# A change to a kernel

A Trainium2 kernel in Tile. Each change is traced through the code before it is run; then its result is given, and at the end why.

## The inputs

From the reference program:

~~~python
D_MODEL = 1024
BATCH = 1
SEQ = 1024
DEPTH = 1
GRID_W = 64
CTX_LEN = 256
MIX_WIDTH = D_MODEL
HY_WIDTH = MIX_WIDTH // 2
RET_WIDTH = MIX_WIDTH - HY_WIDTH
RET_HEADS = 8
RET_HEAD_DIM = RET_WIDTH // RET_HEADS
RET_CHUNK = 128
HY_ORDER = 2
HY_PROJ = (HY_ORDER + 1) * HY_WIDTH
IN_COLS = HY_PROJ + 4 * RET_WIDTH
SHORT_CONV_W = 3
HY_BANDS = 16
HY_EMB = 1 + 2 * HY_BANDS
HY_FILT_HID = 64
HY_DECAY_TARGET = 1e-2
HY_FAST_PCT = 0.3
HY_SLOW_PCT = 1.5
D_FF = 4 * D_MODEL
ROPE_BASE = 10000.0
ROPE_PAIRS_AXIS = RET_HEAD_DIM // 4
NORM_EPS = 1e-6
kernel_name = "hymba_hyena_retnet_dit_block"
F32 = jnp.float32
_drawn_inputs = setup_inputs
def setup_inputs(seed: int = 0) -> dict:
    key = jax.random.key(seed)
    ks = jax.random.split(key, 28)
    def nrm(k, shape, scale):
        return scale * jax.random.normal(k, shape, F32)
    g0 = 1.0 - 2.0 ** (-5.0 - np.arange(RET_HEADS))
    logit0 = jnp.asarray(np.log(g0) - np.log1p(-g0), dtype=F32)
    return {
        "x": nrm(ks[0], (BATCH, SEQ, D_MODEL), 1.0),
        "c": nrm(ks[1], (BATCH, D_MODEL), 1.0),
        "ctx": nrm(ks[2], (BATCH, CTX_LEN, D_MODEL), 1.0),
        "c_ctx": nrm(ks[3], (D_MODEL,), 1.0),
        "w_ada": nrm(ks[4], (DEPTH, D_MODEL, 6 * D_MODEL), 0.2 * D_MODEL ** -0.5),
        "b_ada": nrm(ks[5], (DEPTH, 6 * D_MODEL), 0.02),
        "norm1_g": 1.0 + nrm(ks[6], (DEPTH, D_MODEL), 0.02),
        "w_in": nrm(ks[7], (DEPTH, D_MODEL, IN_COLS), D_MODEL ** -0.5),
        "hy_conv_w": nrm(ks[8], (DEPTH, SHORT_CONV_W, HY_PROJ), SHORT_CONV_W ** -0.5),
        "hy_conv_b": nrm(ks[9], (DEPTH, HY_PROJ), 0.02),
        "hy_f_w1": nrm(ks[10], (DEPTH, HY_EMB, HY_FILT_HID), HY_EMB ** -0.5),
        "hy_f_b1": nrm(ks[11], (DEPTH, HY_FILT_HID), 0.02),
        "hy_f_freq1": 1.0 + nrm(ks[12], (DEPTH, HY_FILT_HID), 0.02),
        "hy_f_w2": nrm(ks[13], (DEPTH, HY_FILT_HID, HY_FILT_HID), HY_FILT_HID ** -0.5),
        "hy_f_b2": nrm(ks[14], (DEPTH, HY_FILT_HID), 0.02),
        "hy_f_freq2": 1.0 + nrm(ks[15], (DEPTH, HY_FILT_HID), 0.02),
        "hy_f_w3": nrm(ks[16], (DEPTH, HY_FILT_HID, 2 * HY_WIDTH), HY_FILT_HID ** -0.5),
        "hy_bias": nrm(ks[17], (DEPTH, HY_WIDTH), 0.5),
        "ret_decay_logit": logit0[None, None, :] + nrm(ks[18], (DEPTH, 2, RET_HEADS), 0.1),
        "ret_gn_g": 1.0 + nrm(ks[19], (DEPTH, RET_WIDTH), 0.02),
        "w_out": nrm(ks[20], (DEPTH, MIX_WIDTH, D_MODEL), MIX_WIDTH ** -0.5),
        "norm2_g": 1.0 + nrm(ks[21], (DEPTH, D_MODEL), 0.02),
        "w_mlp1": nrm(ks[22], (DEPTH, D_MODEL, D_FF), D_MODEL ** -0.5),
        "w_mlp2": nrm(ks[23], (DEPTH, D_FF, D_MODEL), D_FF ** -0.5),
        "norm_f_g": 1.0 + nrm(ks[24], (D_MODEL,), 0.02),
    }
def setup_inputs(seed=0):
    import zlib
    import numpy as np
    out = dict(_drawn_inputs(seed))
    spreads = {}
    factors = {'ctx': 3.018,
     'c_ctx': 8.0,
     'norm1_g': 8.0,
     'hy_conv_b': 8.0,
     'hy_f_w1': 8.0,
     'hy_f_b1': 8.0,
     'hy_f_freq1': 8.0,
     'hy_f_w2': 8.0,
     'hy_f_b2': 8.0,
     'hy_f_freq2': 8.0,
     'hy_f_w3': 8.0,
     'ret_gn_g': 64.0,
     'norm2_g': 36.99,
     'norm_f_g': 7.914}
    for name, (base, spread) in spreads.items():
        noise = np.random.default_rng([zlib.crc32(name.encode()), seed]).standard_normal(out[name].shape)
        drawn = base * np.exp(spread * noise) if base else spread * noise
        out[name] = __import__('jax').numpy.asarray(drawn.astype(out[name].dtype))
    for name, factor in factors.items():
        out[name] = (out[name] * factor).astype(out[name].dtype)
    return out
~~~

## The kernel

This version passes the check below. Parts that the changes do not touch are left out, as marked.

~~~python
import math
from contextlib import ExitStack
import numpy as np
import concourse.bass as bass
import concourse.tile as tile
from concourse import mybir
from concourse._compat import with_exitstack
F32 = mybir.dt.float32
F32R = mybir.dt.float32r
AF = mybir.ActivationFunctionType
ALU = mybir.AluOpType
AX = mybir.AxisListType
PSUM = bass.MemoryType.PSUM
P = 128
D = 1024
T = 1024
CT = 256
KC = D // P
HY = 512
RW = 512
NH = 8
HD = 64
NCH = T // P
# ... lines 24 to 28 left out
QC, KCOL, VC, GC = 1536, 2048, 2560, 3072
# ... lines 30 to 33 left out
def shape_constants():
    f32 = np.float32
    c = {}
    t = (np.arange(T, dtype=f32) * f32(1.0 / f32(T - 1)))[:, None]
    t[-1] = 1.0
    w = (f32(2.0 * math.pi / T) * np.arange(T, dtype=f32))[:, None]
    bands = np.linspace(1e-4, 15, 16, dtype=f32)[None, :]
    ang = (bands * w).astype(np.float64)
    z = np.concatenate([t, np.cos(ang), -np.sin(ang)], axis=-1).astype(f32)
    zt = np.ascontiguousarray(z.T)
    c["zT"] = np.concatenate([zt[:, :512], zt[:, 512:]], axis=0)
    c["deltas"] = np.abs(np.linspace(math.log(1e-2) / 1.5, math.log(1e-2) / 0.3, HY, dtype=f32))
    c["negt"] = np.ascontiguousarray((-t[:, 0]).reshape(NCH, P).T)
# ... lines 47 to 50 left out
    for r in range(1, 8):
        ang = 2 * np.pi * ((p[:, None] * (16 * m[None, :] + r)) % 2048) / 2048.0
        C, S = np.cos(ang), np.sin(ang)
        fwd[r] = np.stack([C, S, -S, 0 * S], 1)
        inv[r] = np.stack([-S.T, C.T, S.T, 0 * S], 1) * 2.0 ** -10
# ... lines 56 to 64 left out
    g = np.zeros((P, 4, P))
    g[:64, 0] = np.cos(a0).T
    g[64:, 1] = np.cos(a8).T
    g[:64, 2] = -np.sin(a0).T
    g[64:, 3] = -np.sin(a8).T
    g[0, 0] = 0.5
    g[0, 2] = 0.5 * (-1.0) ** p
    inv[0] = g * 2.0 ** -10
    c["dft_f"], c["dft_i"] = fwd, inv
    rows = T // 64
    r_, col = np.meshgrid(np.arange(rows, dtype=f32), np.arange(64, dtype=f32), indexing="ij")
    iv = (f32(10000.0) ** (-np.arange(16, dtype=f32) / f32(16))).astype(f32)
# ... lines 77 to 84 stand in the diff
    c["posc"] = np.stack([127 - p, p, 255 - p, 127 - p, p, 128 + p], 1).astype(f32)
    c["posr"] = np.concatenate([np.tile(m + 1.0, (64, 1)), np.tile(128.0 - m, (64, 1))], 0).astype(f32)
    c["ident"] = np.eye(P, dtype=f32)
    return c
# ... lines 89 to 95 stand in the diff
    f = v["ret_decay_logit"].dtype
    head = [v["c"].reshape(KC, P).T, v["c_ctx"].reshape(KC, P).T]
    head += [np.tile(v[n].reshape(64, 1), (2, 1)) for n in ("hy_f_b1", "hy_f_freq1", "hy_f_b2", "hy_f_freq2")]
    a["head"] = np.concatenate(head + [k["negt"]], axis=1)
    a["rates"] = np.concatenate([np.broadcast_to(v["ret_decay_logit"].reshape(1, 16), (P, 16)), k["posc"]], axis=1)
    lay = np.zeros((P, HY + 2 * P), f)
    lay[0:66, 0:HY] = k["zT"]
    for j in range(2):
        lay[33 * j:33 * j + 33, HY + 64 * j:HY + 64 * j + 64] = v["hy_f_w1"][0]
        lay[64 * j:64 * j + 64, HY + P + 64 * j:HY + P + 64 * j + 64] = v["hy_f_w2"][0]
    a["filt1"] = lay
    a["filt2"] = np.concatenate([np.broadcast_to(k["deltas"][None], (P, HY)), np.tile(v["hy_f_w3"][0], (2, 1))], axis=1)
# ... lines 108 to 114 stand in the diff
    return {n: np.ascontiguousarray(m) for n, m in a.items()}
@with_exitstack
def tile_hymba_block(ctx: ExitStack, tc: tile.TileContext, I: dict, out: bass.AP, dbg=None, stop=99):
    nc = tc.nc
    V, A, G, PE, SP = nc.vector, nc.scalar, nc.gpsimd, nc.tensor, nc.sync
    dbg = dbg or (lambda name, ap: None)
    def bc(ap, k, shape):
        return ap.unsqueeze(k).broadcast_to(shape)
    es_open = {}
    def opool(key, bufs=1, **kw):
        st = ExitStack()
        es_open[key] = st
# ... lines 127 to 129 left out
    const = ctx.enter_context(tc.tile_pool(name="const", bufs=1))
# ... lines 131 to 141 left out
    def ps_aux(name):
        return psB.tile([P, 512], F32, tag="aux", name=name)
    def ps_cv(name):
        return psB.tile([P, 512], F32, tag="cv", name=name)
    def mm3(o, lh, ll, rh, rl, first, last, **kw):
        PE.matmul(o, lhsT=lh, rhs=rh, start=first, stop=False, **kw)
        PE.matmul(o, lhsT=lh, rhs=rl, start=False, stop=False, **kw)
        PE.matmul(o, lhsT=ll, rhs=rh, start=False, stop=last, **kw)
    def urgent():
        return tc.high_priority(offset=6000)
    wpool = opool("wpool", side="right")
    def slab(src, nm, dst=None):
        shape = list(src.shape)
        hs = shape[1] // 2
        if dst:
            wh, wl = dst
# ... lines 158 to 160 left out
        for h in range(2):
            ks = slice(hs * h, hs * h + hs)
            raw = wpool.tile([P, hs, shape[2]], F32, tag="wraw", name=f"wr_{nm}{h}")
            SP.dma_start(raw, src[:, ks])
            A.copy(wh[:, ks], raw)
            V.tensor_tensor(wl[:, ks], raw, wh[:, ks].bitcast(F32), op=ALU.subtract)
        return wh, wl
    cols = []
    for hh in range(2):
        cols += [("k", hh, KCOL + 256 * hh), ("v", hh, VC + 256 * hh)]
    for hv in range(2):
        cols += [("x1", hv, X1C + 256 * hv), ("vh", hv, VHC + 256 * hv), ("x0", hv, X0C + 256 * hv)]
    cols += [("g", 0, GC), ("g", 1, GC + 256), ("q", 0, QC), ("q", 1, QC + 256)]
    order = [((kind, j), I["w_in"][col // 256]) for kind, j, col in cols]
    order += [(("o", dh), I["w_out"][dh]) for dh in range(2)]
    slabs = {}
    nxt = [0]
    def prefetch(n=1):
        for _ in range(n):
            if nxt[0] < len(order):
                key, src = order[nxt[0]]
                with urgent() if nxt[0] > 1 else ExitStack():
# ... lines 183 to 186 left out
    eo_d = [tc.dram_tile([P, 2, HY], F32, name=f"eo_d{c}") for c in range(NCH)]
    ones = const.tile([P, P], F32, name="ones")
    cols = const.tile([P, 2 * P], F32, name="cols")
    colsA, ident = cols[:, 0:P], cols[:, P:2 * P]
# ... lines 191 to 196 left out
    SP.dma_start(head, I["head"])
    colsB, negt = head[:, 16:20], head[:, 20:28]
    filt1 = filt.tile([P, 2 * HY], F32, tag="eab", bufs=1, name="filt1")[:, 0:HY + 2 * P]
    SP.dma_start(filt1, I["filt1"])
    zT, fw1, fw2 = filt1[0:66, 0:HY], filt1[0:66, HY:HY + P], filt1[:, HY + P:]
    w1src = I["w_ada"].rearrange("(k p) n -> p k n", p=P)
    wada, xrow = [], []
    def load_x(i):
        xr = start.tile([P, D], F32, tag="xrow", bufs=4, name=f"xr{i}")
        SP.dma_start(xr, I["x"][i * P:(i + 1) * P] if i < 8 else I["ctx"][(i - 8) * P:(i - 7) * P])
        xrow.append(xr)
    for i in range(4):
        load_x(i)
        if i == 0:
            SP.dma_start(cols, I["cols"])
    filt2 = filt.tile([P, 3 * HY], F32, name="filt2")
    delt, fw3 = filt2[:, 0:HY], filt2[:, HY:]
    for k in range(KC):
# ... lines 215 to 218 left out
        if k == 1:
            SP.dma_start(filt2, I["filt2"])
# ... lines 221 to 223 left out
    ropes = ropep.tile([P, 2, NCH, HD], F32, name="ropes")
    SP.dma_start(ropes, I["rope"])
    rates = const.tile([P, 22], F32, name="rates")
    SP.dma_start(rates, I["rates"])
    lz, posc = rates[:, 0:16], rates[:, 16:22]
    def rsqrt_small(dst, var, n, pool, nm, root=True):
# ... lines 230 to 236 left out
        V.tensor_tensor(t, y, y, op=ALU.mult)
        V.scalar_tensor_tensor(t, t, -0.5, var, op0=ALU.mult, op1=ALU.mult)
        V.scalar_tensor_tensor(dst, t, 1.5, y, op0=ALU.add, op1=ALU.mult)
    cs = const.tile([P, KC, 4], F32, name="cs")
# ... lines 241 to 279 left out
    def sin_layer(ps, bcol, fcol, nm):
        arg = filt.tile([P, HY], F32, tag="sarg", name=f"sarg{nm}")
        V.tensor_scalar(arg, ps, colsB[:, bcol:bcol + 1], colsB[:, fcol:fcol + 1], op0=ALU.add, op1=ALU.mult)
        kt = filt.tile([P, HY], F32, tag="skt", bufs=2, name=f"skt{nm}")
        V.tensor_scalar(kt, arg, 1.0 / TWO_PI, MAGIC, op0=ALU.mult, op1=ALU.add)
        V.tensor_scalar(kt, kt, MAGIC, None, op0=ALU.subtract)
# ... lines 286 to 292 left out
    PE.matmul(pf, lhsT=fw1, rhs=zT, start=True, stop=True)
    hT1 = sin_layer(pf, 0, 1, "1")
    pf = ps_cv("pf2")
    PE.matmul(pf, lhsT=fw2, rhs=hT1, start=True, stop=True)
# ... lines 297 to 302 left out
        V.tensor_tensor(st_[other], hT2[own], st_[own].bitcast(F32), op=ALU.subtract)
# ... lines 304 to 311 left out
        V.tensor_tensor(fl_, fs, fh_.bitcast(F32), op=ALU.subtract)
# ... lines 313 to 339 left out
    pt = ps_aux("ptM")
    for j in range(4):
# ... lines 342 to 346 left out
        for i in range(4):
            jj = 4 * j + i
            PE.transpose(pt[:, 4 * jj:4 * jj + 4], mrow[:, i * P:(i + 1) * P], ident[0:4, 0:4])
    ptv = pt[:, 0:64].rearrange("p (j s) -> p j s", s=4)
    V.tensor_tensor(mod1, ptv[:, :, 0:2], bc(colsA[:, BA:BA + 16], 2, [P, 16, 2]), op=ALU.add)
# ... lines 352 to 354 left out
    V.scalar_tensor_tensor(A1, mod1[:, 8:16, :], 1.0, bc(colsA[:, N1:N1 + 8], 2, [P, 8, 2]), op0=ALU.add, op1=ALU.mult)
    dbg("mod1", mod1)
    def norm1_mod(gi, i0, n, k, src):
        nt = n * P
        sc = 0 if gi < 2 else 1
# ... lines 360 to 363 left out
        A.activation(dh, src[:, 0:nt], AF.Identity, bias=B1[:, k, sc:sc + 1], scale=A1[:, k, sc:sc + 1])
        y0 = start.tile([P, 512], F32, tag="y0", bufs=2, name=f"y0{gi}_{k}")
        V.tensor_scalar(y0[:, 0:nt], src[:, 0:nt], A1[:, k, sc:sc + 1], B1[:, k, sc:sc + 1],
                        op0=ALU.mult, op1=ALU.add)
        V.tensor_tensor(dl, y0[:, 0:nt], dh.bitcast(F32), op=ALU.subtract)
    for k in range(KC):
        norm1_mod(0, 0, 4, k, xh0[k])
    sacc = filt.tile([P, HY], F32, tag="sarg", name="sacc")
    def filter_rows(c):
        half, off = c // 4, (c % 4) * P
        own = slice(64 * half, 64 * half + 64)
        dec = filt.tile([P, HY], F32, tag="skt", bufs=2, name=f"dec{c}")
        A.activation(dec, delt, AF.Exp, scale=negt[:, c:c + 1])
        eo = filt.tile([P, 2, HY], F32, tag="eo", bufs=2, name=f"eo{c}")
        for j, (fh_, fl_) in enumerate(fws):
            pe_ = ps_cv(f"peo{c}_{j}")
            PE.matmul(pe_, lhsT=hs2[half][:, off:off + P], rhs=fh_, start=True, stop=False)
            PE.matmul(pe_, lhsT=hs2[half][own, off:off + P], rhs=fl_[own], start=False, stop=True)
# ... lines 382 to 393 left out
    for k in range(KC):
# ... lines 395 to 399 left out
    for k in range(KC):
        norm1_mod(2, 8, 2, k, norm1_T(2, 8, 2, k))
    prefetch()
    for k in range(KC):
# ... lines 404 to 406 left out
    wk = const.tile([P, NH, 2], F32, name="wk")
    wkc = const.tile([P, 2, NH, 2], F32, name="wkc")
    lgd = const.tile([P, NH], F32, name="lgd")
    dcol = const.tile([P, NH], F32, name="dcol")
    le = const.tile([P, 16], F32, name="le")
    A.activation(le, lz, AF.Abs)
    A.activation(le, le, AF.Exp, scale=-1.0)
    ls = const.tile([P, 16], F32, name="ls")
    V.tensor_scalar(ls, le, 2.0, None, op0=ALU.add)
    V.reciprocal(ls, ls)
    V.tensor_tensor(ls, ls, le, op=ALU.mult)
    ls2 = const.tile([P, 16], F32, name="ls2")
    V.tensor_tensor(ls2, ls, ls, op=ALU.mult)
# ... lines 420 to 422 left out
        V.tensor_tensor(lp, lp, ls2, op=ALU.mult)
        V.tensor_scalar(lp, lp, 1.0 / d, None, op0=ALU.add)
    V.tensor_tensor(lp, lp, ls, op=ALU.mult)
    V.tensor_scalar(lz, lz, 0.0, None, op0=ALU.min)
    V.scalar_tensor_tensor(lg, lp, -2.0, lz, op0=ALU.mult, op1=ALU.add)
    for dr in range(2):
        A.activation(wk[:, :, dr], lg[:, 8 * dr:8 * dr + 8], AF.Exp, scale=posc[:, dr:dr + 1])
        for j in range(2):
            A.activation(wkc[:, j, :, dr], lg[:, 8 * dr:8 * dr + 8], AF.Exp, scale=posc[:, 2 + 2 * dr + j:3 + 2 * dr + j])
        V.tensor_copy(lgd[64 * dr:64 * dr + 64], lg[64 * dr:64 * dr + 64, 8 * dr:8 * dr + 8])
    V.tensor_scalar(wk, wk, 0.125, None, op0=ALU.mult)
    V.tensor_scalar(wkc, wkc, 0.125, None, op0=ALU.mult)
    A.activation(dcol, lgd, AF.Exp, scale=128.0)
    pr = ps_cv("prinv")
    for b in range(4):
        PE.matmul(pr[:, 2 * b:2 * b + 2], lhsT=sacc[:, b * P:(b + 1) * P], rhs=ones[:, 0:2], start=True, stop=True)
    rinv = const.tile([P, 4], F32, name="rinv")
    V.tensor_scalar(rinv, pr[:, 0:8:2], 1e-6, None, op0=ALU.add)
# ... lines 441 to 448 left out
    def token_major(key, nm):
        wh, wl = slabs.pop(key)
        for g in range(2):
            ps = ps_mm(f"{nm}{g}")
            pv = ps.rearrange("p b (j n) -> p (b j) n", n=256)
            for j in range(4):
                n = 4 * g + j
                for k in range(KC):
                    mm3(pv[:, j], hxh[k][:, n * P:(n + 1) * P], hxl[k][:, n * P:(n + 1) * P],
                        wh[:, k], wl[:, k], k == 0, k == KC - 1)
            yield g, pv
    def feature_major(key, nm):
        wh, wl = slabs.pop(key)
        for b in range(2):
            ps = ps_mm(f"{nm}{b}")
            for k in range(KC):
                for h in range(2):
                    mm3(ps[:, h], wh[:, k, b * P:(b + 1) * P], wl[:, k, b * P:(b + 1) * P],
                        hxh[k][:, h * 512:(h + 1) * 512], hxl[k][:, h * 512:(h + 1) * 512], k == 0, k == KC - 1)
            yield b, ps.rearrange("p a n -> p (a n)")
    def context(wh, wl, nm):
        ps = ps_aux(nm)
        pv = ps.rearrange("p (j n) -> p j n", n=256)
        for j in range(2):
            for k in range(KC):
# ... lines 474 to 493 stand in the diff
        SP.dma_start(c[:, 0:nb], I[which][r, :, 0:nb])
        return c
    def butterflies(pool, spool, v, n, nm):
        def stt(o, a, c, b, op1):
            V.scalar_tensor_tensor(o, a, c, b, op0=ALU.mult, op1=op1)
        def tt(o, a, b, op):
            V.tensor_tensor(o, a, b, op=op)
        def raw(r):
            return pool.tile([P, 2, n], F32, tag="uraw", bufs=2, name=f"ur{nm}_{r}")
        add, sub = ALU.add, ALU.subtract
        a = pool.tile([P, 4, n], F32, tag="bfa", name=f"bfa{nm}")
# ... lines 505 to 507 left out
        s = spool.tile([P, 2, n], F32, tag="bfs", bufs=2, name=f"bfs{nm}")
# ... lines 509 to 517 left out
        t = spool.tile([P, 2, n], F32, tag="bfs", bufs=2, name=f"bft{nm}")
# ... lines 519 to 559 left out
    def dft_re(o, c, u, r):
        PE.matmul(o, lhsT=c[:, 0], rhs=u[:, 0], start=True, stop=False)
        PE.matmul(o, lhsT=c[:, 1], rhs=u[:, 1], start=False, stop=True)
    def dft_im(o, c, u, r):
        PE.matmul(o, lhsT=c[:, 2], rhs=u[:, 0], start=True, stop=False)
        PE.matmul(o, lhsT=c[:, 3 if r == 0 else 0], rhs=u[:, 1], start=False, stop=True)
    kf_d = [[tc.dram_tile([P, 3, 256], F32, name=f"kf_d{hv}_{r}") for r in range(8)] for hv in range(2)]
    kfp = opool("kfp", side="right")
    for hv in range(2):
        for part in range(2):
            v = kfp.tile([P, NCH, 256], F32, tag="kv", name=f"kv{hv}_{part}")
            for c in range(NCH):
                SP.dma_start(v[:, c], eo_d[c][:, part, hv * 256:(hv + 1) * 256])
            for r, u in butterflies(kfp, kfp, v, 256, f"k{hv}{part}"):
                cst = dft_const(kfp, "dft_f", r, f"k{hv}{part}{r}")
# ... lines 575 to 577 left out
                if r == 0 and part == 0:
                    PE.matmul(px[:, 256:512], lhsT=cst[:, 2], rhs=u[:, 0], start=True, stop=True)
                A.copy(ko, px[:, 0:256])
# ... lines 581 to 583 left out
                if r == 0 and part == 0:
                    k2 = kfp.tile([P, 256], F32, tag="ko", bufs=2, name=f"k2{hv}")
                    A.copy(k2, px[:, 0:256])
                    A.copy(k2[0:1], px[0:1, 256:512])
# ... lines 588 to 593 left out
    def modulation():
# ... lines 595 to 597 left out
        for k in range(KC):
            wa = adp.tile([P, 512], F32, tag="adaw", bufs=3, name=f"adaw{i}_{k}")
            SP.dma_start(wa, w1src[:, k, 2048 + i * 512:2048 + (i + 1) * 512])
            if k == 0:
                V.tensor_scalar(ac, wa, cs[:, 0, 0:1], None, op0=ALU.mult)
            else:
                V.scalar_tensor_tensor(ac, wa, cs[:, k, 0:1], ac, op0=ALU.mult, op1=ALU.add)
        pt = ps_aux(f"pada{i}")
        for j in range(4):
            PE.matmul(pt[:, 2 * j:2 * j + 2], lhsT=ac[:, j * P:(j + 1) * P], rhs=ones[:, 0:2], start=True, stop=True)
        V.tensor_tensor(mod2[:, 4 * i:4 * i + 4], pt[:, 0:8:2], colsA[:, BA + 16 + 4 * i:BA + 20 + 4 * i], op=ALU.add)
# ... lines 609 to 611 left out
    posr, posd = pos[:, 0], pos[:, 1:4]
    SP.dma_start(posr, I["posr"])
    SP.dma_start(posd, I["posd"])
    tab = stp.tile([P, 2, NH, P], F32, tag="Tt", name="tab")
    wqT, msk = tab[:, 0], tab[:, 1]
    with tc.high_priority(offset=-6000):
        for h in range(NH):
            A.activation(wqT[:, h], posr, AF.Exp, scale=lgd[:, h:h + 1])
# ... lines 620 to 628 left out
    for hh in range(2):
        hs = slice(4 * hh, 4 * hh + 4)
        kr = kvp.tile([P, NCH, 256], F32, tag="kr", name=f"kr{hh}")
        wcur = slabs["k", hh]
        for g, ps in token_major(("k", hh), f"pk{hh}"):
            with urgent():
                for m in range(2):
                    n0 = 4 * g + 2 * m
                    rope(kr[:, n0:n0 + 2], ps[:, 2 * m:2 * m + 2], ropes, n0, kvp, f"k{hh}")
            for m in range(2):
                n0 = 4 * g + 2 * m
                pt = ps_aux(f"pkT{hh}_{n0}")
# ... lines 641 to 644 left out
                kt = kvp.tile([P, 2, 256], F32, tag="kt", name=f"kt{hh}_{n0}")
                A.copy(kt.rearrange("p j n -> p (j n)"), pt)
                SP.dma_start(kT_d[hh][n0:n0 + 2].rearrange("j p n -> p j n"), kt)
        pc = context(*wcur, f"pck{hh}")
# ... lines 649 to 656 left out
        for g, ps in token_major(("v", hh), f"pv{hh}"):
# ... lines 658 to 661 left out
            for j in range(4):
# ... lines 663 to 666 left out
                pt = ps_aux(f"pT{hh}_{n}")
# ... lines 668 to 672 left out
        pc = context(*wcur, f"pcv{hh}")
# ... lines 674 to 676 left out
        pt = ps_aux(f"ps0{hh}")
# ... lines 678 to 693 left out
        for dr in range(2):
            rows = slice(64 * dr, 64 * dr + 64)
# ... lines 696 to 709 left out
    scp = opool("scp", side="right")
    vtp = opool("vtp", side="right")
    cvp = opool("cvp", side="right")
    def short_conv(ps, blk, dst):
        A.activation(dst, ps, AF.Identity, bias=colsA[:, CB + blk:CB + blk + 1], scale=colsA[:, CW + 12 + blk:CW + 13 + blk])
# ... lines 715 to 718 left out
    for hv in range(2):
        vT = vtp.tile([P, NCH, 256], F32, tag="vT", name=f"vT{hv}")
        Gs = cvp.tile([P, 2, 8, 256], F32, tag="Gs", name=f"Gs{hv}")
        x1t = []
        for b, ps in feature_major(("x1", hv), f"px1{hv}"):
            x1 = scp.tile([P, T], F32, tag="sc", bufs=3, name=f"x1_{hv}{b}")
            with urgent():
                short_conv(ps, 4 + 2 * hv + b, x1)
            x1t.append(x1)
        for b, ps in feature_major(("vh", hv), f"pvh{hv}"):
            vv = scp.tile([P, T], F32, tag="sc", bufs=3, name=f"vv_{hv}{b}")
            with urgent():
                short_conv(ps, 8 + 2 * hv + b, vv)
# ... lines 732 to 735 left out
            for q in range(2):
                pt = ps_cv(f"pvT{hv}{b}{q}")
                for c in range(4):
                    PE.transpose(pt[:, c * P:(c + 1) * P], vv[:, (4 * q + c) * P:(4 * q + c + 1) * P], ident)
                A.copy(vT[:, 4 * q:4 * q + 4, b * P:(b + 1) * P], pt.rearrange("p (c n) -> p c n", n=P))
        for b, ps in feature_major(("x0", hv), f"px0{hv}"):
            x0 = scp.tile([P, T], F32, tag="sc", bufs=3, name=f"x0_{hv}{b}")
            with urgent():
                short_conv(ps, 2 * hv + b, x0)
# ... lines 745 to 749 left out
        for r, u in butterflies(cvp, scp, vT, 256, f"v{hv}"):
            nm = f"v{hv}{r}"
            cst = dft_const(cvp, "dft_f", r, nm)
            ict = dft_const(cvp, "dft_i", r, nm)
# ... lines 754 to 761 left out
            t2 = cvp.tile([P, 2, 256], F32, tag="pr2", name=f"t2{nm}")
# ... lines 763 to 765 left out
            else:
                V.tensor_tensor(t1, pxv, bc(kf[:, 0], 1, [P, 2, 256]), op=ALU.mult)
            V.tensor_tensor(t2, pxv, bc(kf[:, 1], 1, [P, 2, 256]), op=ALU.mult)
            y = cvp.tile([P, 2, 256], F32, tag="yraw", bufs=2, name=f"y{nm}")
            V.tensor_tensor(y[:, 0], t1[:, 0], t2[:, 1], op=ALU.subtract)
            V.tensor_tensor(y[:, 1], t1[:, 1], t2[:, 0], op=ALU.add)
            pg = ps_cv(f"pG{nm}")
            iv = ict.rearrange("p a n -> p (a n)")
            sl = (slice(0, 256), slice(256, 512)) if r == 0 else (slice(128, 384), slice(0, 256))
            for b in range(2):
                o = pg[:, b * 256:(b + 1) * 256]
                cb = slice(b * P, (b + 1) * P)
                PE.matmul(o, lhsT=y[:, 0, cb], rhs=iv[:, sl[0]], start=True, stop=False)
                PE.matmul(o, lhsT=y[:, 1, cb], rhs=iv[:, sl[1]], start=False, stop=True)
            A.copy(Gs[:, :, r], pg.rearrange("p (b n) -> p b n", b=2))
# ... lines 781 to 786 left out
        def tt(a, b, op, o=None):
            o = tmp() if o is None else o
            V.tensor_tensor(o, a, b, op=op)
            return o
        def stt(a, c, b, op1, o=None):
            o = tmp() if o is None else o
            V.scalar_tensor_tensor(o, a, c, b, op0=ALU.mult, op1=op1)
            return o
        add, sub = ALU.add, ALU.subtract
        re = [Gs[:, :, r, 0:P] for r in range(8)]
        im = [Gs[:, :, r, P:2 * P] for r in range(8)]
        yy = cvp.tile([P, 2, NCH, P], F32, tag="yy", name=f"yy{hv}")
        Y = [yy[:, :, c] for c in range(NCH)]
# ... lines 800 to 829 left out
        for ca, cb, ya, yb, sg in ((C16, S16, 1, 7, 1), (S16, C16, 3, 5, -1)):
            pc_, qc_ = tmp(), tmp()
            A.mul(pc_, d1, ca)
            stt(d3, sg * cb, pc_, add, pc_)
            A.mul(qc_, g1, cb)
            stt(g3, sg * ca, qc_, add, qc_)
# ... lines 836 to 838 left out
        for b in range(2):
            blk = 2 * hv + b
            yv = yy[:, b].rearrange("p c n -> p (c n)")
            for q in range(2):
                cc = slice(q * 512, q * 512 + 512)
                vx = cvp.tile([P, 512], F32, tag="fx", bufs=2, name=f"vxl{blk}{q}")
                SP.dma_start(vx, vx_d[blk][:, cc])
                x0 = cvp.tile([P, 512], F32, tag="fx", bufs=2, name=f"x0l{blk}{q}")
                SP.dma_start(x0, x0_d[blk][:, cc])
                A.activation(vx, vx, AF.Copy, scale=colsA[:, HB + blk:HB + blk + 1])
                V.scalar_tensor_tensor(vx, yv[:, cc], rinv[:, blk:blk + 1], vx, op0=ALU.mult, op1=ALU.add)
                V.tensor_tensor(vx, vx, x0, op=ALU.mult)
                SP.dma_start(mix_d[blk][:, cc], vx)
# ... lines 852 to 879 stand in the diff
    cpool("vtp")
    cpool("scp")
    cpool("adp")
    cpool("hx")
    cpool("ropep")
    xnp = opool("xnp")
    XH = [xnp.tile([P, 4, T], F32, tag=f"XN{i}", name=f"XN{i}") for i in range(2)]
    xn = [XH[k // 4][:, k % 4] for k in range(KC)]
    big = opool("big")
    def place(i, name, dt=F32R):
        return big.tile([P, 4, 512], dt, tag=f"b{i}", name=name)
    rtl = opool("rtl", side="right")
    rtp = opool("rtp", side="right")
    mr = [[place(4 + 2 * h + i, f"mr{h}{i}") for i in range(2)] for h in range(2)]
    o2 = place(8, "o2h"), place(9, "o2l")
    tabq = place(10, "tabq", F32)
    SP.dma_start(tabq.rearrange("p a n -> p (a n)"), tab_d.rearrange("p a h n -> p (a h n)"))
# ... lines 897 to 909 stand in the diff
            raw = mraw[:, (2 * k + q) % 4]
            SP.dma_start(raw, mix_d[k][:, cc])
            hi, lo = mx[q][0][:, k], mx[q][1][:, k]
            A.copy(hi, raw)
            V.tensor_tensor(lo, raw, hi.bitcast(F32), op=ALU.subtract)
    def out_conv(d):
        wh, wl = slabs["o", d // 4]
        cb = slice((d % 4) * P, (d % 4 + 1) * P)
        ps = ps_mm(f"poh{d}")
        for k in range(4):
            for h in range(2):
                mm3(ps[:, h], wh[:, k, cb], wl[:, k, cb], mx[h][0][:, k], mx[h][1][:, k], k == 0, k == 3)
        with urgent():
            V.scalar_tensor_tensor(xn[d], ps.rearrange("p a n -> p (a n)"), gate1[:, d:d + 1], xn[d],
                                   op0=ALU.mult, op1=ALU.add)
        if d % 4 == 3:
            slabs.pop(("o", d // 4))
    def retention(hh, n, ctr, gss):
# ... lines 928 to 935 stand in the diff
        SP.dma_start(vt, v_d[hh][n])
# ... lines 937 to 955 stand in the diff
        for h in range(4):
            cc = slice(h * HD, (h + 1) * HD)
            PE.matmul(po[:, cc], lhsT=sT[:, h], rhs=vt[:, cc], start=True, stop=False)
            PE.matmul(po[:, cc], lhsT=qw[:, h], rhs=st[:, cc], start=False, stop=True)
        pov = po[:, 0:256].rearrange("p (h d) -> p h d", h=4)
        mu = rtp.tile([P, 4], F32, tag="mu", bufs=2, name=f"mu{nm}")
        V.tensor_reduce(mu, pov, axis=AX.X, op=ALU.add)
        V.scalar_tensor_tensor(ctr[:, j].rearrange("p (h d) -> p h d", h=4), bc(mu, 2, [P, 4, HD]), -1.0 / HD, pov,
                               op0=ALU.mult, op1=ALU.add)
        sq = rtp.tile([P, 256], F32, tag="sqo", name=f"sqo{nm}")
        A.activation(sq, ctr[:, j], AF.Square)
        V.tensor_reduce(gss[:, j], sq.rearrange("p (h d) -> p h d", h=4), axis=AX.X, op=ALU.add)
    for k in range(4):
        split_mix(k)
    def group_norm(hh, g, sg, ctr, gss):
        gv = gss.rearrange("p n h -> p (n h)")
        V.tensor_scalar(gv, gv, 1.0 / HD, EPS, op0=ALU.mult, op1=ALU.add)
        rso = rtp.tile([P, 16], F32, tag="rso", bufs=2, name=f"rso{hh}{g}")
# ... lines 974 to 980 stand in the diff
                PE.transpose(pt[:, j * P:(j + 1) * P], ctr[:, j, pr * P:(pr + 1) * P], ident)
# ... lines 982 to 989 stand in the diff
            ctr = ctrs[:, g]
            gss = rtp.tile([P, 4, 4], F32, tag="gss", bufs=2, name=f"gss{hh}{g}")
            for j in range(4):
                retention(hh, 4 * g + j, ctr, gss)
                if hh == 0 and g == 0 and j == 0:
                    for d in range(KC):
                        SP.dma_start(xn[d], I["xT"][d * P:(d + 1) * P])
# ... lines 997 to 1003 stand in the diff
                    prefetch()
                if (hh, g, j) == (0, 0, 3):
                    wo = [slab(I["w_out"][2], "o2", o2)]
                if (hh, g, j) == (1, 0, 0):
                    o3r = wpool.tile([P, 4, 512], F32, tag="wh", bufs=2, name="o3r")
                    SP.dma_start(o3r, I["w_out"][3])
            pending = hh, g, sg, ctr, gss
    group_norm(*pending)
    with urgent():
        wo.append((place(0, "o3h"), place(1, "o3l")))
        for a in range(2):
            hi, lo, raw = [t[:, 2 * a:2 * a + 2] for t in (*wo[1], o3r)]
            A.copy(hi, raw)
            V.tensor_tensor(lo, raw, hi.bitcast(F32), op=ALU.subtract)
    cpool("rtp")
    cpool("rtl")
# ... lines 1020 to 1026 left out
    def split(hi, lo, src):
        A.copy(hi, src)
        V.tensor_tensor(lo, src, hi.bitcast(F32), op=ALU.subtract)
    def block_sums(r, p):
# ... lines 1031 to 1033 left out
        elif p == 6:
            V.tensor_tensor(s, s, a11, op=ALU.subtract)
        elif p == 3:
            V.tensor_tensor(a12, a12, s, op=ALU.subtract)
        elif p == 7:
            V.tensor_tensor(a21, a11, a21, op=ALU.subtract)
        return {1: a11, 5: s, 2: a12, 6: s, 3: a12, 7: a21, 4: a22}[p]
    def w1_load(f):
        if f < NB:
            if f % 2:
                raw = CH[:, 2:4].rearrange("p a n -> p (a n)").rearrange("p (k i m) -> p k i m", k=KC, i=2)
            else:
                raw = w1p.tile([P, KC, 2, P], F32, tag="raw", name=f"w1r{f}")
            for h in range(2):
                SP.dma_start(raw[:, 4 * h:4 * h + 4], I["w_mlp1"][f][:, 4 * h:4 * h + 4])
            s = w1p.tile([P, 4, P], F32, tag="sum", name=f"w1s{f}")
            raws[f] = raw[:, 0:4, 0], raw[:, 4:8, 0], raw[:, 0:4, 1], raw[:, 4:8, 1], s
    def w1_prep(f, p):
        if f < NB:
            with urgent():
# ... lines 1054 to 1057 left out
    with urgent():
# ... lines 1059 to 1061 left out
    x_d = tc.dram_tile([P, KC, T], F32, name="x_d")
    def token_rstd(ss, n, pool, nm):
        pt = ps_cv(f"ptr{nm}")
        for i in range(n):
            PE.matmul(pt[:, 2 * i:2 * i + 2], lhsT=ss[:, i * P:(i + 1) * P], rhs=ones[:, 0:2], start=True, stop=True)
        var = pool.tile([P, n], F32, tag="tvar", name=f"tvar{nm}")
        V.tensor_scalar(var, pt[:, 0:2 * n:2], 1.0 / D, EPS, op0=ALU.mult, op1=ALU.add)
        rs = pool.tile([P, n], F32, tag="trs", name=f"trs{nm}")
        rsqrt_small(rs, var, n, pool, nm)
        return rs
    def out_ret(q):
        cc = slice(512 * q, 512 * q + 512)
        ss = n2p.tile([P, 512], F32, tag="ss", name=f"ss2{q}")
        for dp in range(4):
            ps = ps_mm(f"por{q}{dp}")
            for b in range(2):
                d = 2 * dp + b
                wh, wl = wo[d // 4]
                cb = slice((d % 4) * P, (d % 4 + 1) * P)
                for k in range(4):
                    mm3(ps[:, b], wh[:, k, cb], wl[:, k, cb], mr[q][0][:, k], mr[q][1][:, k], k == 0, k == 3)
            for b in range(2):
                d = 2 * dp + b
                with urgent():
                    V.scalar_tensor_tensor(xn[d][:, cc], ps[:, b], gate1[:, d:d + 1], xn[d][:, cc],
# ... lines 1087 to 1094 left out
        with urgent():
            rs2 = token_rstd(ss, 4, n2p, f"2{q}")
            pb = ps_cv(f"pb2{q}")
            for i in range(4):
                dg = n2p.tile([P, 512], F32, tag="sq2", bufs=2, name=f"dg2{q}{i}")[:, 0:P]
                V.tensor_scalar(dg, ident, rs2[:, i:i + 1], None, op0=ALU.mult)
                PE.matmul(pb[:, i * P:(i + 1) * P], lhsT=ones, rhs=dg, start=True, stop=True)
            rB2 = n2p.tile([P, 512], F32, tag="rB2", name=f"rB2{q}")
            A.copy(rB2, pb)
        return rB2
    B = {}
    def right_factors(q, rB2, some):
        y11, y12, y21, y22 = [XH[i][:, :, 512 * q + 256 * h:512 * q + 256 * h + 256] for i in range(2) for h in range(2)]
        qs = slice(256 * q, 256 * q + 256)
        def part(key, src):
            hi, lo = B[key]
            split(hi[:, :, qs], lo[:, :, qs], src)
        def modulated(i):
            y = XH[i][:, :, 512 * q:512 * q + 512]
            V.tensor_tensor(y, y, bc(rB2, 1, [P, 4, 512]), op=ALU.mult)
            for k in range(4 * i, 4 * i + 4):
                o = xn[k][:, 512 * q:512 * q + 512]
                A.activation(o, o, AF.Identity, bias=B2[:, k:k + 1], scale=A2[:, k:k + 1])
        with urgent():
            if 0 in some:
                modulated(0)
                part("b11", y11)
                V.tensor_tensor(y11, y12, y11, op=ALU.subtract)
# ... lines 1123 to 1125 left out
                for h in range(2):
                    ks = slice(2 * h, 2 * h + 2)
                    u = n2p.tile([P, 512], F32, tag="sq2", bufs=2, name=f"u2{q}{h}").rearrange("p (a n) -> p a n", a=2)
                    V.tensor_tensor(u, y22[:, ks], y11[:, ks], op=ALU.subtract)
                    hi, lo = B["t2"]
# ... lines 1131 to 1154 left out
    KEY = {1: "b11", 2: "b21", 3: "b22", 4: "t4", 5: "t1", 6: "t2", 7: "t3"}
    hid = {}
    def add_product(s, p, w, t):
        bank = BANK[p]
        if p == 1:
            ps = ps_mm(f"pw{s['nm']}")
# ... lines 1161 to 1168 left out
    def mlp1(s, p):
        f, cols = s["f"], s["cols"]
        w = w1[f, p]
        hi, lo = B[KEY[p]]
        x = add_product(s, p, [(w[:, 0, k], w[:, 1, k]) for k in range(4)], [(hi[:, k], lo[:, k]) for k in range(4)])
        def snap(nm):
            s[nm] = evs.tile([P, 512], F32, tag=nm, name=f"{nm}_{s['nm']}")[:, cols]
# ... lines 1176 to 1194 left out
    def mlp1_hidden(f):
# ... lines 1196 to 1198 left out
        V.scalar_tensor_tensor(c2, c2, 0.0, c2, op0=ALU.max, op1=ALU.mult)
        b11, b12, b21, b22 = c1[:, 0], c1[:, 1], c2[:, 0], c2[:, 1]
        t1 = stg.tile([P, 512], F32, tag="t1", name=f"ht1_{f}")
        t2 = stg.tile([P, 512], F32, tag="t2", name=f"ht2_{f}")
# ... lines 1203 to 1213 left out
        V.tensor_tensor(a22, a21, a22, op=ALU.add)
        V.tensor_tensor(a21, a11, a21, op=ALU.subtract)
        V.tensor_tensor(a11, a22, a11, op=ALU.subtract)
        V.tensor_tensor(a12, a12, a11, op=ALU.subtract)
# ... lines 1218 to 1297 left out
        nm = f"f{cols.start}{h}{d}"
# ... lines 1299 to 1308 left out
        nt, nm = w // P, f"f{h}{cols.start}"
# ... lines 1310 to 1331 left out
        bank = xb if BANK[p] == "x" else yb
# ... lines 1333 to 1381 left out
~~~

## The check

Each version is built for the chip and then run in the instruction-level simulator with its race detector on. The run must end, and the outputs must be finite and agree with the reference within bounds. A version can fail by a data race, a semaphore race, a deadlock, NaN or inf, wrong values, a read of memory that it has not written, or a refusal by the build. The simulator fills memory that was never written with NaN and refuses most reads of bytes that still belong to an earlier tile. Tile gives a tile its slot at its first write; tiles of one tag take their slots in the order in which the code first writes them, while other ready work may be reordered; a deadlock over slots is found when the kernel is built. The race detector takes semaphore waits and drains, with what follows from them, as order. Queue order serves between TensorE's matmuls and transposes, except in the row-tile case below; on another engine it does not order a compute instruction's write after an earlier compute instruction's read, whatever the distance. It also counts as data races, when nothing orders them, two engines on one PSUM bank and 32-partition quadrant, reads included; two matmuls from different row tiles of one tiling mode into one bank and quadrant; and two Pool instructions in which different Q7 cores both read or both write the same 16 partitions, the cores being counted from each operand's start partition. A wait on an engine's compute instruction covers its earlier compute instructions. Most reads of SBUF or PSUM bytes last written under another tensor's name are refused, padding included.

## Change 1, to the kernel above

~~~diff
--- before.py
+++ after.py
@@ -77,8 +77,9 @@
     ang = np.concatenate([r_.reshape(-1, 1) * iv, col.reshape(-1, 1) * iv], axis=-1).astype(f32)
     ang = ang.astype(np.float64)
     cs, sn = np.cos(ang).astype(f32), np.sin(ang).astype(f32)
-    rc = np.repeat(cs, 2, axis=1)
-    rs = np.stack([-sn, sn], axis=-1).reshape(T, HD)
+    rc = np.concatenate([cs, cs], axis=1)
+    rs = np.concatenate([-sn, sn], axis=1)
+    c["ropeT"] = np.ascontiguousarray(np.stack([np.tile(rc.T, (2, 1)), np.tile(rs.T, (2, 1))], 1))
     c["rope"] = np.ascontiguousarray(np.stack([rc, rs], 0).reshape(2, NCH, P, HD).transpose(2, 0, 1, 3))
     dm = m[None, :] - p[:, None]
     c["posd"] = np.stack([np.maximum(dm, 0), np.maximum(-dm, 0), 0.125 * np.eye(P)], 1).astype(f32)
@@ -89,7 +90,7 @@
 def lay_out(inputs):
     v = {n: np.ascontiguousarray(a) for n, a in inputs.items()}
     k = shape_constants()
-    a = {n: k[n] for n in ("dft_f", "dft_i", "rope", "posd", "posr")}
+    a = {n: k[n] for n in ("dft_f", "dft_i", "rope", "ropeT", "posd", "posr")}
     vecs = [v[n].reshape(-1) for n in ("norm1_g", "b_ada", "hy_conv_w", "hy_conv_b", "hy_bias", "ret_gn_g", "norm2_g",
                                        "norm_f_g")]
     a["cols"] = np.concatenate([np.concatenate(vecs).reshape(P, P).T, k["ident"]], axis=1)
@@ -108,7 +109,10 @@
     a["x"], a["ctx"] = v["x"][0], v["ctx"][0]
     a["xT"] = v["x"][0].T
     a["w_ada"] = v["w_ada"][0]
-    a["w_in"] = v["w_in"][0].reshape(KC, P, -1, 256).transpose(2, 1, 0, 3)
+    w = v["w_in"][0].copy()
+    for c0 in (QC, KCOL):
+        w[:, c0:c0 + 512] = w[:, c0:c0 + 512].reshape(D, NH, 32, 2).transpose(0, 1, 3, 2).reshape(D, 512)
+    a["w_in"] = w.reshape(KC, P, -1, 256).transpose(2, 1, 0, 3)
     a["w_out"] = v["w_out"][0].reshape(2, 4, P, 2, 512).transpose(0, 3, 2, 1, 4).reshape(4, P, 4, 512)
     a["w_mlp1"] = v["w_mlp1"][0].reshape(KC, P, 2, NB, P).transpose(3, 1, 0, 2, 4)
     a["w_mlp2"] = v["w_mlp2"][0].reshape(2, NB, P, 2, 512).transpose(1, 3, 0, 2, 4)
@@ -474,20 +478,16 @@
                 mm3(pv[:, j], hch[:, k, j * P:(j + 1) * P], hcl[:, k, j * P:(j + 1) * P],
                     wh[:, k], wl[:, k], k == 0, k == KC - 1)
         return pv
-    def rope(dst, ps, tab, n0, pool, nm, twice=None, tag="rope2", bufs=1):
+    def rope(dst, ps, tab, n0, pool, nm):
         n = dst.shape[1]
         V.tensor_tensor(dst.rearrange("p n (h d) -> p n h d", h=4), ps.rearrange("p n (h d) -> p n h d", h=4),
                         bc(tab[:, 0, n0:n0 + n], 2, [P, n, 4, HD]), op=ALU.mult)
-        t2 = pool.tile([P, n, 256], F32, tag=tag, bufs=bufs, name=f"rp{nm}{n0}")
+        t2 = pool.tile([P, n, 256], F32, tag="rope2", name=f"rp{nm}{n0}")
         for j in range(n):
-            V.tensor_tensor(t2[:, j].rearrange("p (h i s) -> p h i s", h=4, s=2),
-                            ps[:, j].rearrange("p (h i s) -> p h i s", h=4, s=2)[:, :, :, ::-1],
-                            bc(tab[:, 1, n0 + j].rearrange("p (i s) -> p i s", s=2), 1, [P, 4, 32, 2]), op=ALU.mult)
-        if twice is None:
-            V.tensor_tensor(dst, dst, t2, op=ALU.add)
-        else:
-            V.tensor_tensor(twice, bc(dst.rearrange("p n (h d) -> p (n h) d", h=4), 2, [P, 4 * n, 2, HD]),
-                            bc(t2.rearrange("p n (h d) -> p (n h) d", h=4), 2, [P, 4 * n, 2, HD]), op=ALU.add)
+            V.tensor_tensor(t2[:, j].rearrange("p (h s i) -> p h s i", h=4, s=2),
+                            ps[:, j].rearrange("p (h s i) -> p h s i", h=4, s=2)[:, :, ::-1],
+                            bc(tab[:, 1, n0 + j].rearrange("p (s i) -> p s i", s=2), 1, [P, 4, 2, 32]), op=ALU.mult)
+        V.tensor_tensor(dst, dst, t2, op=ALU.add)
     def dft_const(pool, which, r, nm):
         nb = 4 if r == 0 else 3
         c = pool.tile([P, 4, P], F32, tag=which, bufs=2, name=f"{which}_{nm}")
@@ -852,28 +852,32 @@
                 dbg(f"mix{blk}_{q}", vx)
     if stop <= 3:
         return
-    sg_d = [tc.dram_tile([2, P, 1024], F32, name=f"sg_d{hh}") for hh in range(2)]
-    q2_d = [tc.dram_tile([NCH, P, 8 * HD], F32, name=f"q2_d{hh}") for hh in range(2)]
+    sg_d = [tc.dram_tile([P, T], F32, name=f"sg_d{i}") for i in range(4)]
+    q_d = [tc.dram_tile([2 * P, T], F32, name=f"q_d{hh}") for hh in range(2)]
     for hh in range(2):
-        for g, ps in token_major(("g", hh), f"pgt{hh}"):
-            sg = scp.tile([P, 4, 256], F32, tag="sc", bufs=3, name=f"sg{hh}{g}")
+        for b, ps in feature_major(("g", hh), f"pgt{hh}"):
+            sg = scp.tile([P, T], F32, tag="sc", bufs=3, name=f"sg{hh}{b}")
             with urgent():
                 A.activation(sg, ps, AF.Silu)
-                SP.dma_start(sg_d[hh][g], sg.rearrange("p n d -> p (n d)"))
-            if hh + g < 2:
+                SP.dma_start(sg_d[2 * hh + b], sg)
+            if hh + b < 2:
                 modulation()
         prefetch()
+    rot = vtp.tile([P, NCH, 256], F32, tag="vT", name="rot").rearrange("p c n -> p (c n)").rearrange(
+        "p (s t) -> p s t", s=2)
+    SP.dma_start(rot, I["ropeT"])
     for hh in range(2):
-        for g, ps in token_major(("q", hh), f"pq{hh}"):
+        for b, ps in feature_major(("q", hh), f"pq{hh}"):
             with urgent():
-                for m in range(2):
-                    n0 = 4 * g + 2 * m
-                    q2 = scp.tile([P, 2, 4, 2, HD], F32, tag="sc", bufs=3, name=f"q2{hh}{n0}")
-                    qr = scp.tile([P, 2, 256], F32, tag="bfs", bufs=2, name=f"qr{hh}{n0}")
-                    rope(qr, ps[:, 2 * m:2 * m + 2], ropes, n0, scp, f"q{hh}",
-                         twice=q2.rearrange("p j h r d -> p (j h) r d"), tag="bfs", bufs=2)
-                    SP.dma_start(q2_d[hh][n0:n0 + 2].rearrange("j p n -> p j n"),
-                                 q2.rearrange("p j h r d -> p j (h r d)"))
+                qf = scp.tile([P, T], F32, tag="sc", bufs=3, name=f"qf{hh}{b}")
+                A.copy(qf, ps)
+                qs = scp.tile([P, T], F32, tag="sc", bufs=3, name=f"qs{hh}{b}")
+                for i in range(4):
+                    SP.dma_start(qs[32 * i:32 * i + 32], qf[32 * (i ^ 1):32 * (i ^ 1) + 32])
+                V.tensor_tensor(qs, qs, rot[:, 1], op=ALU.mult)
+                V.tensor_tensor(qf, qf, rot[:, 0], op=ALU.mult)
+                V.tensor_tensor(qf, qf, qs, op=ALU.add)
+                SP.dma_start(q_d[hh][b * P:(b + 1) * P], qf)
         if hh == 0:
             prefetch()
     cpool("cvp")
@@ -897,13 +901,8 @@
     wqT, msk = [tabq[:, 2 * i:2 * i + 2].rearrange("p a (h n) -> p (a h) n", n=P) for i in range(2)]
     mx = [[place(2 * h + i, f"mx{h}{i}") for i in range(2)] for h in range(2)]
     ctrs = place(11, "ctrs", F32).rearrange("p a n -> p (a n)").rearrange("p (b j n) -> p b j n", b=2, j=4)
-    sgqz = place(12, "sgqz", F32)
-    sg = sgqz[:, 0:2].rearrange("p a n -> p (a n)").rearrange("p (j n) -> p j n", j=4)
+    sgs = place(12, "sgs", F32)
     mraw = place(13, "mraw", F32)
-    qz = [sgqz[:, 2 + i].rearrange("p (h n) -> p h n", h=4) for i in range(2)]
-    with urgent():
-        for t in qz:
-            V.memset(t, 0.0)
     def split_mix(k):
         for q in range(2):
             cc = slice(q * 512, q * 512 + 512)
@@ -928,8 +927,9 @@
         hs = slice(4 * hh, 4 * hh + 4)
         j = n % 4
         nm = f"{hh}_{n}"
-        q2 = rtl.tile([P, 4, 2 * HD], F32, tag="q2", bufs=2, name=f"q2l{nm}")
-        SP.dma_start(q2.rearrange("p h d -> p (h d)"), q2_d[hh][n])
+        q2 = rtl.tile([P, 4, P], F32, tag="q2", bufs=2, name=f"q2l{nm}")
+        for r in range(2):
+            SP.dma_start(q2[64 * r:64 * r + 64], q_d[hh].rearrange("(h d) t -> d h t", h=4)[:, :, n * P:(n + 1) * P])
         kt = rtl.tile([P, 2, P], F32, tag="ktl", bufs=2, name=f"ktl{nm}")
         SP.dma_start(kt.rearrange("p a n -> p (a n)"), kT_d[hh][n])
         vt = rtl.tile([P, 256], F32, tag="vtl", bufs=2, name=f"vtl{nm}")
@@ -937,19 +937,12 @@
         st = rtl.tile([P, 256], F32, tag="stl", bufs=2, name=f"stl{nm}")
         SP.dma_start(st[0:64], st_d[hh][0, n])
         SP.dma_start(st[64:128], st_d[hh][1, 7 - n])
-        pq = ps_aux(f"pqd{nm}")
+        qw = rtp.tile([P, 4, P], F32, tag="qw", bufs=2, name=f"qw{nm}")
+        V.tensor_tensor(qw, q2, wqT[:, hs], op=ALU.mult)
+        pc = ps_aux(f"psc{nm}")
         for h in range(4):
-            PE.transpose(pq[:, h * P:(h + 1) * P], q2[:, h], ident)
-        pqv = pq.rearrange("p (h c) -> p h c", h=4)
-        qw = rtp.tile([P, 4, P], F32, tag="qw", bufs=2, name=f"qw{nm}")
-        V.tensor_tensor(qw, pqv, wqT[:, hs], op=ALU.mult)
-        qT = qz[n % 2]
-        A.copy(qT[0:64, 0:4:2], pqv[0:64, 0:4:2])
-        A.copy(qT[64:128, 1:4:2], pqv[64:128, 1:4:2])
-        pc = ps_aux(f"psc{nm}")
-        for pr in range(2):
-            PE.matmul(pc[:, pr * 256:(pr + 1) * 256], lhsT=kt[:, pr],
-                      rhs=qT[:, 2 * pr:2 * pr + 2].rearrange("p h c -> p (h c)"), start=True, stop=True)
+            rows = slice(64 * (h % 2), 64 * (h % 2) + 64)
+            PE.matmul(pc[:, h * P:(h + 1) * P], lhsT=kt[rows, h // 2], rhs=q2[rows, h], start=True, stop=True)
         sT = rtp.tile([P, 4, P], F32, tag="sT", bufs=2, name=f"sT{nm}")
         V.tensor_tensor(sT, pc.rearrange("p (h c) -> p h c", h=4), msk[:, hs], op=ALU.mult)
         po = ps_cv(f"po{nm}")
@@ -974,7 +967,6 @@
         rsqrt_small(rso, gv, 16, rtp, f"o{hh}{g}")
         zv = ctr.rearrange("p n (h d) -> p (n h) d", h=4)
         V.tensor_tensor(zv, zv, bc(rso, 2, [P, 16, HD]), op=ALU.mult)
-        V.tensor_tensor(ctr, ctr, sg, op=ALU.mult)
         for pr in range(2):
             pt = ps_cv(f"pz{hh}{g}{pr}")
             for j in range(4):
@@ -982,8 +974,9 @@
             blk = 2 * hh + pr
             gn = colsA[:, GN + blk:GN + blk + 1]
             hi, lo = mr[g][0][:, blk], mr[g][1][:, blk]
-            A.activation(hi, pt, AF.Copy, scale=gn)
-            V.scalar_tensor_tensor(lo, pt, gn, hi.bitcast(F32), op0=ALU.mult, op1=ALU.subtract)
+            V.scalar_tensor_tensor(sg[:, pr], pt, gn, sg[:, pr], op0=ALU.mult, op1=ALU.mult)
+            A.copy(hi, sg[:, pr])
+            V.tensor_tensor(lo, sg[:, pr], hi.bitcast(F32), op=ALU.subtract)
     pending = None
     for hh in range(2):
         for g in range(2):
@@ -997,7 +990,9 @@
                 if j == 1 and pending:
                     group_norm(*pending)
                 if j == 1:
-                    SP.dma_start(sg.rearrange("p n d -> p (n d)"), sg_d[hh][g])
+                    sg = sgs[:, 2 * g:2 * g + 2]
+                    for pr in range(2):
+                        SP.dma_start(sg[:, pr], sg_d[2 * hh + pr][:, 512 * g:512 * g + 512])
                 if j % 2:
                     out_conv(4 * hh + 2 * g + j // 2)
                 if (hh, g, j) == (0, 0, 1):
~~~

### Trace

1. The hunks in order.
- Tables: `rc`, `rs` go to half-split layout; new `ropeT` [128, 2, 1024].
- `lay_out`: passes `ropeT`; permutes q and k columns of `w_in` within each head.
- `rope`: swaps halves of 32 instead of neighbours; `twice` is removed.
- Gate and q projections: `feature_major`, tiles [P, T] in tag "sc", `rot` in tag "vT", DRAM `sg_d` (4 × [P, T]) and `q_d` (2 × [256, T]), four SBUF-to-SBUF DMAs from `qf` to `qs`.
- `sgqz`, `qz` and their memsets go; `sgs` takes place 12.
- `retention`: `q2` [P, 4, 128] loaded by two DMAs; `pq` transposes and the `qT` copies go; four K=64 matmuls into `pc` (tag "aux").
- `group_norm`: the gate is applied after the transpose, in place on `sg[:, pr]`.
- Main loop: `sg` is a half of `sgs`, loaded by two DMAs at j == 1.

2. Permutation and tables. Does the k path stay consistent? `reshape(D, NH, 32, 2).transpose(0, 1, 3, 2)` puts old column 2i+s at s·32+i. For s=0, `rope` gives x_even·cos + x_odd·(−sin); for s=1, x_odd·cos + x_even·sin. That equals the old pairing `np.stack([-sn, sn], axis=-1)`. QC=1536 and KCOL=2048 each span 512 columns, both multiples of 256. q and k are permuted alike, so their contraction over d is unchanged, and the state `st` has k-dims as rows, met by `qw` in the same order. The context k path at lines 649 to 656 is left out; it uses the same permuted slab `wcur`.

3. Feature-major q. Block b holds heads 2b and 2b+1 of half hh: partitions 0-31 s=0, 32-63 s=1, and again for 64-127. `32 * (i ^ 1)` gives the pairs 0←32, 32←0, 64←96, 96←64, so all 128 partitions of `qs` are written. `ropeT[:, 0]` is `rc.T` [64, 1024] tiled twice, `ropeT[:, 1]` has −sin on rows 0-31 and 64-95. So `qf` = q·cos + swapped·(∓sin), matching step 2. All three vector operations have inputs starting at partition 0. The overwrite of `qf` after the DMA reads is a tracked tile dependency.

4. Slots. Can "sc" with bufs=3 deadlock? First writes run sg00, sg01, sg10, sg11, qf00, qs00, qf01, qs01 and on to qs11. Each sg is released after its store; at most `qf` and `qs` of one block must be live together, 2 of 3. Each tile is 4096 bytes per partition, the size of `x1`. `rot` is [P, 8, 256] like `vT`, 8 KiB, filled whole by one DMA; it takes the single slot once vT1's readers finish, and those do not depend on `rot`. No cycle forms here.

5. The `q2` load. `q_d[hh]` row b·128 + 64·(h%2) + d equals h·64 + d, which is what `"(h d) t -> d h t"` reads. Both r=0 and r=1 load the same [64, 4, 128] block, so each partition half holds all four heads, as the old transposes of the doubled q2 did. Runs are 512 bytes, the partition stays in dim 0 on the SBUF side. All 256 rows are stored by b=0,1 before. `qw = q2 * wqT[:, hs]` has two SBUF inputs at partition 0, shape [P, 4, 128].

6. The score matmuls. `pc = ps_aux(...)` is `psB.tile([P, 512], F32, tag="aux")`, one 2 KiB bank. The loop by hand:
- h=0: rows 0:64, `kt[0:64, 0]`, out columns 0:128.
- h=1: rows 64:128, `kt[64:128, 0]`, columns 128:256.
- h=2: rows 0:64, `kt[0:64, 1]`, columns 256:384.
- h=3: rows 64:128, `kt[64:128, 1]`, columns 384:512.
Values agree with the old zero-padded form, where even heads sat on rows 0:64 and odd on 64:128. Each has `start=True, stop=True` on its own columns, so cleared bits lose no partial sum.
Do they collide? Every matmul has K=64 and M=128, so all four share one tiling mode and write partitions 0-127, all four quadrants of the bank. The Trainium skill, page "TensorE: Matmul & The Clock Gate", states that the row position of a tile follows the start partition of `lhsT` and `rhs`, and that matmuls in distinct row groups run concurrently. So h=0 is row tile 0 and h=1 is row tile 64. The Trainium skill, page "PSUM — Partial Sum Buffer", states that different row tiles cannot access one bank at the same time, that software must synchronise them, and that disjoint columns of one bank and quadrant still collide.

7. Does any wait separate h=0 from h=1? The four matmuls are adjacent on TensorE, with nothing between them in the loop. Their inputs `kt` and `q2` come from DMAs: h=1 may wait on the r=1 load of `q2[64:128]`, but that DMA does not follow from matmul h=0, so the wait orders nothing between the two. Tile gives these two TensorE instructions queue order only, and the check does not accept queue order across row tiles of one tiling mode that write one bank and quadrant. The pairs (0,1), (1,2), (2,3) are unordered in every call. The removed form used K=128 on full partitions, which had a single row tile. The `filter_rows` pair mixes a K=128 and a K=64 matmul per `pe_` tile, two tiling modes, so it is a different case. The finding: a PSUM bank conflict in `psc0_0`, at hh=0, n=0.

8. The gate. `sgs` is [P, 4, 512]; g=0 uses slices 0:2, g=1 uses 2:4. `sg_d[2*hh+pr][:, 512g:512g+512]` is features of block `blk` by the 512 tokens of group g, the layout of `pt` after the four transposes. Trip (0,0): load at j=1 into 0:2, `pending` takes it. Trip (0,1), j=1: `group_norm` reads 0:2, load goes to 2:4. Trip (1,0), j=1: `group_norm(0,1)` reads 2:4, load overwrites 0:2, last used by `group_norm(0,0)`, tracked on the same tile. Last: (1,1) loads 2:4 and the final call reads it. The `scalar_tensor_tensor` has one PSUM tensor input, `pt`, which is allowed, and VectorE is now the only non-PE reader of `pt`. Every slice is written under `sgs` before its read.

9. Removed blocks. The memsets served only `qz`, which is gone. The `pq` tile is gone; `pc` still waits for an earlier "aux" tile's readers through the slot. Space does not grow: `q2` stays 2 KiB, place 12 stays 8 KiB.

10. Weighing. Layouts, slots and first writes close in steps 2 to 5, 8 and 9. The one fault is in steps 6 and 7: matmuls from row tiles 0 and 64 of one tiling mode into the same bank and quadrants with no wait between them. It holds on every schedule and is met at the first `retention` call. The forecast is a data race.

Verdict before the run: it fails with a data race (chance of passing: 5 in 100).

### Result

The version failed with a data race.

~~~text
PsumBankConflict: PSUM bank conflict (core 0): PE WRITE(psc0_0_5045) and the earlier PE WRITE(psc0_0_5045) both use PSUM bank 4, partitions 0-31, and nothing orders them: the earlier instruction is PE instruction #2523 and engine PE is only synchronized with PE instructions through #2516. PSUM collision: two Tensor Engine matmuls from different row tiles (stationary operands at SBUF partitions 0 and 64, tiling mode 64x128) write the same PSUM bank quadrant (partitions 0-127 and 0-127) without ordering. The PE array runs different row tiles of one tiling mode concurrently; on trn2 this is NRT error 1004 (PSUM_COLLISION) at 4 or more fp32 columns per matmul and silently wrong sums at 1-2 columns.
Prior Instruction I-5046 :  PE Matmult wait:S[DMAHW0_49]>=752 out=[dt.float32@psc0_0_5045_set:[[512, 128], [1, 128]]] in=[dt.float32@q2l0_0_5033_set:[[512, 64], [1, 128]], dt.float32@ktl0_0_5036_set:[[256, 64], [1, 128]]] start_tensor_calc=True stop_tensor_calc=True tile_size=(64, 128) tile_position=(0, 0) 
Current Instruction I-5047 :  PE Matmult wait:S[DMAHW7_49]>=736 out=[dt.float32@psc0_0_5045_set+128:[[512, 128], [1, 128]]] in=[dt.float32@q2l0_0_5033_set+32896:[[512, 64], [1, 128]], dt.float32@ktl0_0_5036_set+16384:[[256, 64], [1, 128]]] start_tensor_calc=True stop_tensor_calc=True tile_size=(64, 128) tile_position=(64, 0) 
~~~

## Trying a fix

Steps 6 and 7 found this: in `psc0_0`, I-5046 is h=0 at tile_position (0, 0), I-5047 is h=1 at (64, 0) and +128. PE #2523 exceeds the synchronized #2516. Here each row tile gets its own PSUM tile; sharing one would need a wait or an explicit drain between heads of different row tiles.

~~~diff
--- before.py
+++ after.py
@@ -940,10 +940,12 @@
         qw = rtp.tile([P, 4, P], F32, tag="qw", bufs=2, name=f"qw{nm}")
         V.tensor_tensor(qw, q2, wqT[:, hs], op=ALU.mult)
-        pc = ps_aux(f"psc{nm}")
-        for h in range(4):
-            rows = slice(64 * (h % 2), 64 * (h % 2) + 64)
-            PE.matmul(pc[:, h * P:(h + 1) * P], lhsT=kt[rows, h // 2], rhs=q2[rows, h], start=True, stop=True)
         sT = rtp.tile([P, 4, P], F32, tag="sT", bufs=2, name=f"sT{nm}")
-        V.tensor_tensor(sT, pc.rearrange("p (h c) -> p h c", h=4), msk[:, hs], op=ALU.mult)
+        for r in range(2):
+            rows = slice(64 * r, 64 * r + 64)
+            pc = ps_aux(f"psc{nm}_{r}")
+            for i in range(2):
+                PE.matmul(pc[:, i * P:(i + 1) * P], lhsT=kt[rows, i], rhs=q2[rows, 2 * i + r], start=True, stop=True)
+            V.tensor_tensor(sT[:, r:4:2], pc[:, 0:256].rearrange("p (h c) -> p h c", h=2),
+                            msk[:, 4 * hh + r:4 * hh + 4:2], op=ALU.mult)
         po = ps_cv(f"po{nm}")
         for h in range(4):
~~~

Heads 0 and 2 share row tile 0 and one bank, heads 1 and 3 row tile 64 and another. If "aux" has one slot, the second tile waits for the mask multiply of the first, which is order enough and no cycle. Only the 256 written columns are read, and the stepped slices fill all four heads of `sT`. No tag or SBUF byte is added. The remaining risk is a fault later than `psc0_0`, such as the gate, which the trace cleared. Chance of passing: 90 in 100.

The patched version passed the check.

The run confirms that the race in `psc0_0` is gone and that nothing else in the change fails the check; the patched version was not run on a chip. The patch cures the fault: each row tile gets its own PSUM tile. It gives up the single mask multiply and, if "aux" has a single slot (`psB` is not printed), any overlap of the two row tiles. The try's "and another" bank rests on those left-out lines: with a single slot the two tiles would use one bank in turn, kept apart by the wait for the first mask multiply. The K=64 scores and the rest of the change stay.

## Why change 1 failed

The Trainium skill, page "PSUM — Partial Sum Buffer", gives the rule: different row tiles may not access one bank at the same time, and software must keep them apart. Before the change, `lhsT=kt[:, pr]` spanned 128 partitions against the zero-padded `qT`, a single row tile, so queue order was enough. A chip would be harmed too: that page reports error 1004 at 4 or more fp32 columns per matmul, and these write 128.

The trace in hindsight. Steps 6 and 7 decided it, and they hold.

The patch touches only the score matmuls and the `sT` product, so the pass of the patched version settles, in the simulator, the layouts, slots and first writes of steps 2 to 5 and 8, and the left-out context path that step 2 named. Step 6 took one bank per tile without the printed `psB` definition; the message places both reported writes in bank 4. Step 7's remark on `filter_rows` assumed the unprinted shape of `hs2`. The pairs (1,2) and (2,3) are not reported by the run. The trace named no second fault, and the last run showed none.

To carry over. When a change replaces a full-partition matmul by matmuls of K=64 or less whose operands start at different row tiles, list the PSUM tile and output partitions of each: two matmuls from different row tiles of one tiling mode that would write one PSUM bank and 32-partition quadrant need separate PSUM tiles, operands on a single row tile, or a wait or an explicit drain between them, since disjoint columns of one bank and quadrant still collide.
